# A change to a kernel

A Trainium2 kernel in Tile for eight cores. Each change is traced through the code before it is run; then its result is given, and at the end why.

## The inputs

From the reference program:

~~~python
D_MODEL = 1024
BATCH = 1
SEQ = 128
DEPTH = 2
DEC_BATCH = 1
DEC_SEQ = 1024
PAST_LEN = 128
GRID_W = 64
N_MIXERS = 2
EXPAND = 2
D_INNER = EXPAND * D_MODEL
N_HEADS = 8
HEAD_DIM = D_INNER // (2 * N_HEADS)
V_DIM = 2 * HEAD_DIM
AXIS_DIM = HEAD_DIM // 2
ROPE_BASE = 10000.0
N_FOURIER_GROUPS = 8
FOURIER_GROUP_DIM = D_INNER // N_FOURIER_GROUPS
N_FOURIER_LAYERS = (DEPTH + 1) // 2
N_ATTN_LAYERS = DEPTH // 2
Q_BLOCK = 128
EPS = 1e-6
LAMBDA_STD = 0.1
kernel_name = 'hybrid_fnet_diffattn_dit_step'
_drawn_inputs = setup_float32
def setup_float32(seed: int = 0) -> dict:
    key = jax.random.key(0)
    ks = jax.random.split(key, 19)
    nrm = jax.random.normal
    f32 = jnp.float32
    return {
        'x_prompt': nrm(ks[0], (BATCH, SEQ, D_MODEL), f32),
        'x_sample': nrm(ks[1], (DEC_BATCH, DEC_SEQ, D_MODEL), f32),
        'cache_k': nrm(ks[2], (DEC_BATCH, N_ATTN_LAYERS, PAST_LEN, N_HEADS, 2 * HEAD_DIM), f32),
        'cache_v': nrm(ks[3], (DEC_BATCH, N_ATTN_LAYERS, PAST_LEN, N_HEADS, V_DIM), f32),
        'c': nrm(ks[4], (DEC_BATCH, D_MODEL), f32),
        'c_ctx': nrm(ks[5], (D_MODEL,), f32),
        'norm_g': 1.0 + 0.01 * nrm(ks[6], (DEPTH, D_MODEL), f32),
        'w_ada': 0.5 * D_MODEL ** -0.5 * nrm(ks[7], (DEPTH, D_MODEL, 3 * D_MODEL), f32),
        'b_ada': 0.01 * nrm(ks[8], (DEPTH, 3 * D_MODEL), f32),
        'w_in_fourier': D_MODEL ** -0.5 * nrm(ks[9], (N_FOURIER_LAYERS, D_MODEL, 2 * D_INNER), f32),
        'w_out_fourier': D_INNER ** -0.5 * nrm(ks[10], (N_FOURIER_LAYERS, D_INNER, D_MODEL), f32),
        'w_in_attn': D_MODEL ** -0.5 * nrm(ks[11], (N_ATTN_LAYERS, D_MODEL, 4 * D_INNER), f32),
        'w_out_attn': D_INNER ** -0.5 * nrm(ks[12], (N_ATTN_LAYERS, D_INNER, D_MODEL), f32),
        'lam_q1': LAMBDA_STD * nrm(ks[13], (N_ATTN_LAYERS, HEAD_DIM), f32),
        'lam_k1': LAMBDA_STD * nrm(ks[14], (N_ATTN_LAYERS, HEAD_DIM), f32),
        'lam_q2': LAMBDA_STD * nrm(ks[15], (N_ATTN_LAYERS, HEAD_DIM), f32),
        'lam_k2': LAMBDA_STD * nrm(ks[16], (N_ATTN_LAYERS, HEAD_DIM), f32),
        'subln_g': 1.0 + 0.01 * nrm(ks[17], (N_ATTN_LAYERS, V_DIM), f32),
        'final_norm_g': 1.0 + 0.01 * nrm(ks[18], (D_MODEL,), f32),
    }
def setup_float32(seed=0):
    import zlib
    import numpy as np
    out = dict(_drawn_inputs(seed))
    spreads = {}
    factors = {'cache_k': 7.531,
     'cache_v': 6.55,
     'norm_g': 5.907,
     'b_ada': 4.032,
     'lam_q1': 64.0,
     'lam_k1': 64.0,
     'lam_q2': 7.231,
     'lam_k2': 7.907,
     'subln_g': 63.831,
     'final_norm_g': 32.638}
    for name, (base, spread) in spreads.items():
        noise = np.random.default_rng([zlib.crc32(name.encode()), seed]).standard_normal(out[name].shape)
        drawn = base * np.exp(spread * noise) if base else spread * noise
        out[name] = __import__('jax').numpy.asarray(drawn.astype(out[name].dtype))
    for name, factor in factors.items():
        out[name] = (out[name] * factor).astype(out[name].dtype)
    return out
def setup_inputs():
    return {k: jnp.asarray(v).astype(jnp.bfloat16) for k, v in setup_float32(0).items()}
~~~

## The kernel

This version passes the check below.

~~~python
import math
import numpy as np
import concourse.bass as bass
from concourse import mybir
G = [list(range(8))]
BF = mybir.dt.bfloat16
F16 = mybir.dt.float16
F32 = mybir.dt.float32
AF = mybir.ActivationFunctionType
OP = mybir.AluOpType
AX = mybir.AxisListType
EPS = 1e-6
LAM_INIT = 0.8 - 0.6 * math.exp(-0.3)
def input_shard_spec():
    eight = ("core_a", "core_b", "hbm")
    return {
        "w_ada": (None, None, eight),
        "cache_k": (None, None, None, eight, None),
        "cache_v": (None, None, None, eight, None),
    }
def _tables():
    c = np.arange(256)
    def cs(f, a, b, n):
        return f(2 * np.pi * ((a[:, None] * b[None, :]) % n) / n)
    kc = np.arange(129)
    cc = cs(np.cos, c, kc, 256)
    ss = cs(np.sin, c, kc, 256)
    tp = np.concatenate([cc, ss], 1) / 1024.0
    tm = np.concatenate([cc, -ss], 1) / 1024.0
    t = np.stack([tp, tm], 0).reshape(2, 2, 128, 258).transpose(2, 0, 1, 3)
    m = np.arange(512)
    n = np.arange(512)
    cn = cs(np.cos, m, n, 1024).reshape(4, 128, 512).transpose(1, 0, 2)
    sn = cs(np.sin, m, n, 1024).reshape(4, 128, 512).transpose(1, 0, 2)
    seq = np.stack([cn, sn], 1)
    mp = np.arange(128)
    sc = math.sqrt(1024.0 / 128.0)
    seqp = np.stack([cs(np.cos, mp, mp, 128) * sc, cs(np.sin, mp, mp, 128) * sc], 1)
    alt = ((-1.0) ** np.arange(514))[None, :]
    rows = np.repeat(np.arange(16), 64)
    cols = np.tile(np.arange(64), 16)
    inv = 10000.0 ** (-np.arange(0, 64, 2) / 64.0)
    ar, ac = rows[:, None] * inv, cols[:, None] * inv
    ang = np.concatenate([ar, ar, ac, ac], -1).T
    rope = np.stack([np.cos(ang), np.sin(ang)], 1)
    rot = np.zeros((128, 128))
    for a in (0, 64):
        for j in range(32):
            rot[a + 32 + j, a + j] = -1.0
            rot[a + j, a + 32 + j] = 1.0
    eye = np.eye(128)
    f16 = lambda x: np.ascontiguousarray(x).astype(np.float16)
    return dict(
        t=f16(t.reshape(128, -1)),
        seq=f16(seq.reshape(128, -1)),
        seqp=f16(seqp.reshape(128, -1)),
        alt=f16(alt),
        altc=f16(np.repeat(((-1.0) ** np.arange(128))[:, None], 2, 1)),
        rope=f16(rope.reshape(128, -1)),
        re=f16(np.concatenate([rot, eye], 1)),
        eye32=np.eye(128, dtype=np.float32),
    )
def kernel(tc, ins, outs):
    nc = tc.nc
    V, S, PE, PL, SP = nc.vector, nc.scalar, nc.tensor, nc.gpsimd, nc.sync
    T = {k: nc.inline_tensor(v, name="tab_" + k) for k, v in _tables().items()}
    from contextlib import ExitStack
    with ExitStack() as es:
        pool = es.enter_context(tc.sbuf_pool(name="main", bufs=1))
        p0g = tc.sbuf_pool(name="p0", bufs=1)
        p0 = p0g.__enter__()
        cst = p0.tile([128, 2, 8], BF, name="cst")
        S.dma_start(out=cst[:, 0, :], in_=ins["c_ctx"].rearrange("(p k) -> p k", k=8))
        S.dma_start(out=cst[:, 1, :], in_=ins["c"][0].rearrange("(p k) -> p k", k=8))
        re = pool.tile([128, 256], F16, name="re")
        S.dma_start(out=re[:], in_=T["re"][:, :])
        wada = [p0.tile([128, 8, 384], BF, name=f"wada{l}") for l in range(2)]
        SP.dma_start(out=wada[0][:], in_=ins["w_ada"][0].rearrange("(p k) c -> p k c", k=8))
        xs_ = ins["x_sample"][0].rearrange("(n t) c -> t n c", t=128)
        xt = p0.tile([128, 9, 1024], BF, name="xt")
        for a in (0, 2):
            SP.dma_start(out=xt[:, a : a + 2, :], in_=xs_[:, a : a + 2, :])
        rows = p0.tile([74, 128], BF, name="rows")
        S.dma_start(out=rows[0:16, :], in_=ins["norm_g"].rearrange("l (k p) -> (l k) p", p=128))
        S.dma_start(out=rows[16:64, :], in_=ins["b_ada"].rearrange("l (k p) -> (l k) p", p=128))
        S.dma_start(out=rows[64:72, :], in_=ins["final_norm_g"].rearrange("(k p) -> k p", p=128))
        S.dma_start(out=rows[72:74, :], in_=ins["subln_g"][0].rearrange("(k p) -> k p", p=128))
        pid = SP.partition_id()
        wf = p0.tile([128, 8, 512], BF, name="wf")
        wfi = ins["w_in_fourier"][0].rearrange("(k p) c -> p k c", p=128)
        SP.dma_start(out=wf[:, :, 0:256], in_=wfi[:, :, bass.ds(pid * 256, 256)])
        warm = pool.tile([128, 1], F32, name="warm")
        V.memset(warm[:], 0.0)
        S.activation(warm[:], warm[:], AF.Exp)
        rot, eye = re[:, 0:128], re[:, 128:256]
        eyeb = pool.tile([128, 128], BF, name="eyeb")
        V.tensor_copy(eyeb[:], eye)
        ones = pool.tile([128, 128], BF, name="ones")
        V.memset(ones[:], 1.0)
        epsb = pool.tile([128, 1], F32, name="epsb")
        V.memset(epsb[:], EPS)
        mhalf = pool.tile([128, 80], F32, name="mhalf")
        V.memset(mhalf[:], -0.5)
        ps1 = tc.psum_pool(name="ps1", bufs=8)
        psp = ps1.__enter__()
        def bank(dt=F32, shape=(128, 512)):
            return psp.tile(list(shape), dt, name="acc", tag="acc")
        def allgather(dst, src, stream=None, pat="R p f -> S p R f"):
            with tc.collective(replica_groups=G, shared_outs=[dst], sems=1, stream=stream) as cc:
                (r,) = cc.sems
                inc = cc.remote_dma_broadcast_einops(dst, src, remote_sem=r, repeat=pat)
                cc.wait_inc(r, inc, acquire=[dst])
        def alltoall(dst, src, stream=None, pat="R p S f -> S p R f"):
            with tc.collective(replica_groups=G, shared_outs=[dst], sems=1, stream=stream) as cc:
                (r,) = cc.sems
                inc = cc.remote_dma_broadcast_einops(dst, src, remote_sem=r, rearrange=pat)
                cc.wait_inc(r, inc, acquire=[dst])
        cth = p0.tile([128, 2, 8], F32, name="cth")
        S.activation(cth[:], cst[:], AF.Tanh, scale=0.5)
        chi = p0.tile([128, 8, 2], F16, name="chi")
        V.scalar_tensor_tensor(chi[:].rearrange("p k c -> p c k"), cth[:], 1.0, cst[:], op0=OP.add, op1=OP.mult)
        def ada(l):
            a_ps = bank(F32, (128, 6))
            for j in range(3):
                for k in range(8):
                    PE.matmul(
                        a_ps[:, 2 * j : 2 * j + 2], wada[l][:, k, j * 128 : (j + 1) * 128], chi[:, k, :],
                        start=(k == 0), stop=(k == 7),
                    )
            am = pool.tile([128, 6], F32, name=f"am{l}")
            V.tensor_scalar(am[:], a_ps[:], 0.5, None, OP.mult)
            aa = pool.tile([128, 8, 6], F32, name=f"aa{l}")
            allgather(aa[:], am[:])
            return aa
        def params(l, aa):
            m = pool.tile([128, 24, 2], F32, name=f"m{l}")
            V.tensor_tensor(
                m[:], aa[:].rearrange("p r (j c) -> p (r j) c", c=2),
                gT[:, 16 + 24 * l : 40 + 24 * l].unsqueeze(2).to_broadcast([128, 24, 2]), op=OP.add,
            )
            gn = pool.tile([128, 8, 2], F32, name=f"gn{l}")
            V.scalar_tensor_tensor(
                gn[:], m[:, 8:16, :], 1.0, gT[:, 8 * l : 8 * l + 8].unsqueeze(2).to_broadcast([128, 8, 2]),
                op0=OP.add, op1=OP.mult,
            )
            return m[:, 0:8, :], gn, m[:, 16:24, :]
        ss = pool.tile([128, 9], F32, name="ss")
        ms = pool.tile([128, 9], F32, name="ms")
        rvx = pool.tile([128, 9], F32, name="rvx")
        xnA = pool.tile([128, 5, 1024], F16, name="xnA", tag="gA")
        xnB = pool.tile([128, 4, 1024], F16, name="xnB", tag="gB")
        xn = [xnA[:, 0:2], xnA[:, 2:4], xnB[:, 0:2], xnB[:, 2:4], xnA[:, 4:5]]
        def normalize(g):
            t0, t1 = 2 * g, min(2 * g + 2, 9)
            for t in range(t0, t1):
                if t % 2 == 0:
                    sq = p0.tile([128, 1024], BF, name="sqa", tag="sqa", bufs=1)
                    S.activation(sq[:], xt[:, t, :], AF.Square, accum_out=ss[:, t : t + 1])
                else:
                    sq = p0.tile([128, 1024], BF, name="sqv", tag="sqv", bufs=1)
                    V.scalar_tensor_tensor(
                        sq[:], xt[:, t, :], 1.0, xt[:, t, :], op0=OP.mult, op1=OP.mult, accum_out=ss[:, t : t + 1]
                    )
            V.tensor_scalar(ms[:, t0:t1], ss[:, t0:t1], 1.0 / 1024, EPS, OP.mult, OP.add)
            PL.tensor_tensor(rvx[:, t0:t1], ms[:, t0:t1], mhalf[:, 0 : t1 - t0], op=OP.pow)
            for t in range(t0, t1):
                V.tensor_scalar(xn[g][:, t - t0, :], xt[:, t, :], rvx[:, t : t + 1], None, OP.mult)
        hAB = pool.tile([128, 2, 8, 512], F16, name="hAB", tag="hAB")
        hA, hB = hAB[:, 0], hAB[:, 1]
        hP = pool.tile([128, 8, 128], F16, name="hP", tag="hP", bufs=1)
        normalize(0)
        normalize(1)
        aa0 = ada(0)
        def hold(dst, after):
            PL.tensor_copy(dst, after)
        late = aa0[:, 7, 0:2]
        for a in (4, 6):
            hold(xt[:, a, 0:2], late)
            SP.dma_start(out=xt[:, a : a + 2, :], in_=xs_[:, a : a + 2, :])
        hold(wf[:, 0, 256:258], late)
        SP.dma_start(out=wf[:, :, 256:512], in_=wfi[:, :, bass.ds(pid * 256 + 2048, 256)])
        hold(xt[:, 8, 0:2], late)
        SP.dma_start(out=xt[:, 8, :], in_=ins["x_prompt"][0])
        tt = p0.tile([128, 2, 2, 258], F16, name="tt")
        hold(tt[:, 0, 0, 0:2], late)
        SP.dma_start(out=tt[:].rearrange("p a b c -> p (a b c)"), in_=T["t"][:, :])
        seq = p0.tile([128, 2, 4, 512], F16, name="seq")
        hold(seq[:, 0, 0, 0:2], late)
        SP.dma_start(out=seq[:].rearrange("p a b c -> p (a b c)"), in_=T["seq"][:, :])
        seqp = p0.tile([128, 2, 128], F16, name="seqp")
        hold(seqp[:, 0, 0:2], late)
        SP.dma_start(out=seqp[:].rearrange("p a b -> p (a b)"), in_=T["seqp"][:, :])
        alt = p0.tile([1, 514], F16, name="alt")
        hold(alt[:, 0:2], late[0:1])
        SP.dma_start(out=alt[:], in_=T["alt"][:, :])
        altc = p0.tile([128, 2], F16, name="altc")
        hold(altc[:, 0:2], late)
        SP.dma_start(out=altc[:], in_=T["altc"][:, :])
        hold(wada[1][:, 0, 0:2], late)
        SP.dma_start(out=wada[1][:], in_=ins["w_ada"][1].rearrange("(p k) c -> p k c", k=8))
        xa = p0.tile([80, 1024], BF, name="xa")
        xb = p0.tile([64, 1024], BF, name="xb")
        hold(xa[:, 0:2], late[0:80])
        SP.dma_start(out=xa[0:64, :], in_=ins["x_sample"][0][bass.ds(pid * 64, 64), :])
        SP.dma_start(out=xa[64:80, :], in_=ins["x_prompt"][0][bass.ds(pid * 16, 16), :])
        hold(xb[:, 0:2], late[0:64])
        for q in range(4):
            SP.dma_start(out=xb[16 * q : 16 * q + 16, :], in_=ins["x_sample"][0][bass.ds(pid * 16 + 512 + 128 * q, 16), :])
        wof = pool.tile([128, 16, 1024], BF, name="wof", tag="W32")
        for q in range(4):
            hold(wof[:, 4 * q, 0:2], late)
            SP.dma_start(out=wof[:, 4 * q : 4 * q + 4, :], in_=ins["w_out_fourier"][0].rearrange("(k p) c -> p k c", p=128)[:, 4 * q : 4 * q + 4, :])
        wa = pool.tile([128, 8, 4, 256], BF, name="wa", tag="W16")
        wai = ins["w_in_attn"][0].rearrange("(k p) c -> p k c", p=128)
        def load_wa(j, after):
            hold(wa[:, 0, j, 0:2], after)
            SP.dma_start(out=wa[:, :, j], in_=wai[:, :, bass.ds(pid * 256 + 2048 * j, 256)])
        rope = pool.tile([128, 2, 1024], F16, name="rope")
        hold(rope[:, 0, 0:2], late)
        SP.dma_start(out=rope[:].rearrange("p a b -> p (a b)"), in_=T["rope"][:, :])
        ck = pool.tile([128, 256], BF, name="ck")
        hold(ck[:, 0:2], late)
        SP.dma_start(out=ck[:], in_=ins["cache_k"][0, 0, :, 0, :])
        lamv = pool.tile([128, 4, 128], BF, name="lamv")
        hold(lamv[:, 0, 0:2], late)
        for j, nm in enumerate(("lam_q1", "lam_k1", "lam_q2", "lam_k2")):
            SP.dma_start(out=lamv[:, j, :], in_=ins[nm][0].partition_broadcast(128))
        subr = pool.tile([128, 256], BF, name="subr")
        hold(subr[:, 0:2], late)
        SP.dma_start(out=subr[:], in_=ins["subln_g"][0].partition_broadcast(128))
        eye32 = pool.tile([128, 128], F32, name="eye32")
        hold(eye32[:, 0:2], late)
        SP.dma_start(out=eye32[:], in_=T["eye32"][:, :])
        r_ps = bank(BF, (128, 74))
        PE.transpose(r_ps[:], rows[:], eyeb[0:74, 0:74])
        gT = pool.tile([128, 74], F32, name="gT")
        V.tensor_copy(gT[:], r_ps[:])
        par = [params(0, aa0)]
        def mod0(dst, k, src, cond, n):
            sh, gn, _ = par[0]
            if n == 1 or k % 2:
                S.activation(
                    dst[:, k, :], src, AF.Identity, scale=gn[:, k, cond : cond + 1], bias=sh[:, k, cond : cond + 1]
                )
            else:
                V.tensor_scalar(
                    dst[:, k, :], src, gn[:, k, cond : cond + 1], sh[:, k, cond : cond + 1], OP.mult, OP.add
                )
        def modulate0(dst, gs, cond):
            n = sum(2 if g < 4 else 1 for g in gs)
            for k in range(8):
                ps = bank(F16, (128, n, 128))
                for j in range(n):
                    PE.transpose(ps[:, j, :], xn[gs[j // 2]][:, j % 2, k * 128 : (k + 1) * 128], eye)
                mod0(dst, k, ps[:].rearrange("p a b -> p (a b)"), cond, n)
        modulate0(hA, (0, 1), 1)
        uT = p0.tile([128, 2, 512], F16, name="uT")
        uR = p0.tile([128, 2, 514], F16, name="uR")
        uP = p0.tile([128, 2, 128], F16, name="uP")
        gS = p0.tile([128, 2, 1024], F16, name="gS")
        gP = p0.tile([128, 2, 128], F16, name="gP")
        V.memset(uR[:, :, 0:1], 0.0)
        def silu2(dst, src, n, p):
            th = p.tile([128, 512], F16, name="th", tag="th", bufs=2)
            S.activation(th[:, :n], src, AF.Tanh, scale=0.5)
            V.scalar_tensor_tensor(dst, th[:, :n], 1.0, src, op0=OP.add, op1=OP.mult)
        def project0(ci, h):
            ps = bank()
            hh = (hA, hB)[h]
            for k in range(8):
                PE.matmul(ps[:], wf[:, k, ci * 128 : (ci + 1) * 128], hh[:, k, :], start=(k == 0), stop=(k == 7))
            if ci >= 2:
                silu2(gS[:, ci - 2, h * 512 : (h + 1) * 512], ps[:], 512, p0)
            elif h == 0:
                S.copy(uT[:, ci, :], ps[:])
            else:
                V.tensor_copy(uR[:, ci, 1:513], ps[:, ::-1])
        def project0p():
            psP = bank(F32, (128, 4, 128))
            for ci in range(4):
                for k in range(8):
                    PE.matmul(psP[:, ci, :], wf[:, k, ci * 128 : (ci + 1) * 128], hP[:, k, :], start=(k == 0), stop=(k == 7))
            V.tensor_copy(uP[:], psP[:, 0:2, :])
            silu2(gP[:].rearrange("p a b -> p (a b)"), psP[:, 2:4, :].rearrange("p a b -> p (a b)"), 256, p0)
        for ci in range(4):
            project0(ci, 0)
        normalize(2)
        normalize(3)
        modulate0(hB, (2, 3), 1)
        project0(0, 1)
        project0(1, 1)
        normalize(4)
        modulate0(hP, (4,), 0)
        project0p()
        x0T = pool.tile([128, 8, 144], F32, name="x0T")
        NT = (80, 64)
        OFF = (0, 80)
        def transpose_x0(h, src):
            n = NT[h]
            p2 = bank(BF, (128, 8, n))
            for k in range(8):
                PE.transpose(p2[:, k, :], src[:, k * 128 : (k + 1) * 128], eyeb[:n, :n])
            S.copy(x0T[:, :, OFF[h] : OFF[h] + n], p2[:])
        lp = pool.tile([128, 2, 128], F32, name="lp")
        V.tensor_tensor(lp[:, 0], lamv[:, 0], lamv[:, 1], op=OP.mult)
        V.tensor_tensor(lp[:, 1], lamv[:, 2], lamv[:, 3], op=OP.mult)
        ls = pool.tile([128, 2], F32, name="ls")
        V.tensor_reduce(ls[:], lp[:], AX.X, OP.add)
        le = pool.tile([128, 2], F32, name="le")
        S.activation(le[:], ls[:], AF.Exp)
        nlam = pool.tile([128, 1], F32, name="nlam")
        V.tensor_tensor(nlam[:], le[:, 1:2], le[:, 0:1], op=OP.subtract)
        V.tensor_scalar(nlam[:], nlam[:], -LAM_INIT, None, OP.add)
        A = p0.tile([128, 4, 512], F16, name="A")
        def spread(dst, src, parts):
            sv = src.rearrange("p (a b) -> p a b", a=2)
            dv = dst.rearrange("p (a b) -> p a b", a=4)
            V.tensor_copy(dv[:parts, 0:4:2, :], sv[:parts, :, 0:128])
            S.copy(dv[:parts, 1:4:2, :], sv[:parts, :, 128:0:-1])
        def channel_dft():
            for i in range(4):
                ps = bank(F32, (128, 258))
                for ct in range(2):
                    PE.matmul(ps[:], uT[:, ct, 128 * i : 128 * i + 128], tt[:, 0, ct, :], start=(ct == 0), stop=False)
                for ct in range(2):
                    PE.matmul(ps[:], uR[:, ct, 128 * i : 128 * i + 128], tt[:, 1, ct, :], start=False, stop=(ct == 1))
                spread(A[:, i, :], ps[:], 128)
            ps = bank(F32, (1, 258))
            for ct in range(2):
                PE.matmul(ps[:], uR[:, ct, 512:513], tt[:, 0, ct, :], start=(ct == 0), stop=(ct == 1))
            spread(Am[:], ps[:], 1)
            ps = bank(F32, (128, 258))
            for ct in range(2):
                PE.matmul(ps[:], uP[:, ct, :], tt[:, 0, ct, :], start=(ct == 0), stop=(ct == 1))
            spread(AP_[:], ps[:], 128)
        Am = p0.tile([1, 512], F16, name="Am")
        AP_ = p0.tile([128, 512], F16, name="AP_")
        channel_dft()
        P1, P2, Q1, Q2 = bank(), bank(), bank(), bank()
        for b_, (ps, c0, cs_) in enumerate(((Q1, 256, 1), (P1, 0, 0), (Q2, 384, 1), (P2, 128, 0))):
            for i in range(4):
                PE.matmul(ps[:], A[:, i, c0 : c0 + 128], seq[:, cs_, i, :], start=(i == 0), stop=(cs_ == 1 and i == 3))
            if cs_ == 0:
                PE.matmul(ps[:], Am[:, c0 : c0 + 128], alt[:, 0:512], start=False, stop=True)
        pm = bank(F32, (128, 2))
        for j in range(2):
            for i in range(4):
                PE.matmul(pm[:, j : j + 1], A[:, i, 128 * j : 128 * j + 128], altc[:, 0:1], start=(i == 0), stop=False)
            PE.matmul(pm[:, j : j + 1], Am[:, 128 * j : 128 * j + 128], alt[:, 0:1], start=False, stop=True)
        fP, fQ = bank(F32, (128, 2, 128)), bank(F32, (128, 2, 128))
        for j in range(2):
            PE.matmul(fP[:, j, :], AP_[:, 128 * j : 128 * j + 128], seqp[:, 0, :], start=True, stop=True)
            PE.matmul(fQ[:, j, :], AP_[:, 256 + 128 * j : 384 + 128 * j], seqp[:, 1, :], start=True, stop=True)
        project0(2, 1)
        project0(3, 1)
        transpose_x0(0, xa)
        transpose_x0(1, xb)
        oA = p0.tile([128, 8, 2, 80], F16, name="oA")
        oB = p0.tile([128, 8, 2, 64], F16, name="oB")
        qs = p0.tile([128, 2, 512], F16, name="qs")
        qP = p0.tile([128, 2, 128], F16, name="qP")
        S.copy(qP[:], fQ[:])
        dP = p0.tile([128, 2, 128], F16, name="dP")
        V.tensor_tensor(dP[:, 0], fP[:, 0], qP[:, 0], op=OP.subtract)
        V.tensor_tensor(dP[:, 1], fP[:, 1], qP[:, 1], op=OP.add)
        for j in range(2):
            V.tensor_tensor(
                oA[:, :, j, 64:80], dP[:, j].rearrange("p (r t) -> p r t", r=8),
                gP[:, j].rearrange("p (r t) -> p r t", r=8), op=OP.mult,
            )
        S.copy(qs[:, 0], Q1[:])
        S.copy(qs[:, 1], Q2[:])
        d = p0.tile([128, 2, 512], F16, name="d")
        e = p0.tile([128, 2, 512], F16, name="e")
        for j, ps in enumerate((P1, P2)):
            V.tensor_tensor(d[:, j], ps[:], qs[:, j], op=(OP.subtract, OP.add)[j])
            V.tensor_tensor(
                oA[:, :, j, 0:64], d[:, j].rearrange("p (r t) -> p r t", r=8),
                gS[:, j, 0:512].rearrange("p (r t) -> p r t", r=8), op=OP.mult,
            )
        rA = p0.tile([128, 8, 160], F16, name="rA")
        alltoall(rA[:], oA[:].rearrange("p s j t -> p s (j t)"), "x")
        for j in (1, 0, 2):
            load_wa(j, rA[:, 7, 0:2])
        for j, ps in enumerate((P1, P2)):
            V.tensor_copy(e[:, j, 0:1], pm[:, j : j + 1])
            V.tensor_tensor(e[:, j, 1:512], ps[:, 511:0:-1], qs[:, j, 511:0:-1], op=(OP.add, OP.subtract)[j])
            V.tensor_tensor(
                oB[:, :, j, :].rearrange("p r (q t) -> p q r t", q=4), e[:, j].rearrange("p (q r t) -> p q r t", q=4, r=8),
                gS[:, j, 512:1024].rearrange("p (q r t) -> p q r t", q=4, r=8), op=OP.mult,
            )
        rB = p0.tile([128, 8, 128], F16, name="rB")
        alltoall(rB[:], oB[:].rearrange("p s j t -> p s (j t)"), "y")
        load_wa(3, rB[:, 7, 0:2])
        par.append(params(1, ada(1)))
        x1T = pool.tile([128, 8, 144], F32, name="x1T")
        h1m = [pool.tile([128, 8, 80], F16, name="h1A"), pool.tile([128, 8, 64], F16, name="h1B")]
        h1g = [pool.tile([128, 8, 640], F16, name="hgA", tag="gA"), pool.tile([128, 8, 512], F16, name="hgB", tag="gB")]
        ones32 = pool.tile([80, 128], F32, name="ones32")
        V.memset(ones32[:], 1.0)
        SEG = {0: (0, 80, ((0, 64, 1), (64, 80, 0))), 1: (80, 64, ((0, 64, 1),)), 2: (80, 48, ((0, 48, 1),)), 3: (128, 16, ((0, 16, 1),))}
        def outproj(ch, ct, w, src, gate, xin, xout, sq, getbank):
            off, n, parts = SEG[ch]
            r = src[:].rearrange("p r (j t) -> p (r j) t", j=2)
            ps = getbank(F32, (128, n))
            for k in range(16):
                PE.matmul(ps[:], w[:, k, ct * 128 : (ct + 1) * 128], r[:, k, :], start=(k == 0), stop=(k == 15))
            for a, b, cond in parts:
                V.scalar_tensor_tensor(
                    xout[:, ct, off + a : off + b], ps[:, a:b], gate[:, ct, cond : cond + 1],
                    xin[:, ct, off + a : off + b], op0=OP.mult, op1=OP.add,
                )
            S.activation(sq[:, ct, 0:n], xout[:, ct, off : off + n], AF.Square)
        def rstd(ch, sq, getbank, p):
            n = SEG[ch][1]
            st = getbank(F32, (80, 1))
            for k in range(8):
                PE.matmul(st[:n], sq[:, k, 0:n], ones[:, 0:1], start=(k == 0), stop=(k == 7))
            ms = p.tile([80, 1], F32, name="oms1", tag="oms1", bufs=2)
            S.activation(ms[:n], st[:n], AF.Sqrt, bias=epsb[:n], scale=1.0 / 1024)
            rv = p.tile([80, 1], F32, name="orv1", tag="orv1", bufs=2)
            V.reciprocal(rv[:n], ms[:n])
            return rv
        wsq = pool.tile([128, 1], F32, name="wsq")
        V.tensor_scalar(wsq[:], gS[:, 1, 1023:1024], 0.0, 1.0, OP.mult, OP.add)
        S.activation(wsq[:], wsq[:], AF.Sqrt)
        gt1 = par[1][2]
        for h, src in enumerate((rA, rB)):
            n = NT[h]
            sqx = pool.tile([128, 8, 80], BF, name="sqx", tag="sqx", bufs=2)
            for ct in range(8):
                outproj(h, ct, wof, src, par[0][2], x0T, x1T, sqx, bank)
            rv = rstd(h, sqx, bank, pool)
            dv = pool.tile([80, 80], F32, name="dv", tag="dv", bufs=2)
            V.tensor_scalar(dv[:n, :n], eye[:n, :n], rv[:n], None, OP.mult)
            bc = bank(F32, (128, n))
            PE.matmul(bc[:], ones32[:n, :], dv[:n, :n], start=True, stop=True)
            for q in range(2):
                V.tensor_tensor(
                    h1m[h][:, 4 * q : 4 * q + 4], x1T[:, 4 * q : 4 * q + 4, OFF[h] : OFF[h] + n],
                    bc[:].unsqueeze(1).to_broadcast([128, 4, n]), op=OP.mult,
                )
            allgather(h1g[h][:], h1m[h][:].rearrange("p k t -> p (k t)"), "xy"[h])
            if h == 1:
                S.activation(wsq[:], wsq[:], AF.Exp)
        p0g.__exit__(None, None, None)
        p1 = es.enter_context(tc.sbuf_pool(name="p1", bufs=1, reuse_waits="tile"))
        getbank = [bank]
        def bank2(dt=F32, shape=(128, 512)):
            return getbank[0](dt, shape)
        vt = p1.tile([128, 9, 256], BF, name="vt")
        SP.dma_start(out=vt[:, 8, :], in_=ins["cache_v"][0, 0, :, 0, :])
        woa = pool.tile([128, 16, 1024], BF, name="woa", tag="W32")
        hAB = pool.tile([128, 2, 8, 512], F16, name="hAB1", tag="hAB")
        hA, hB = hAB[:, 0], hAB[:, 1]
        hP = pool.tile([128, 8, 128], F16, name="hP", tag="hP", bufs=1)
        def modulate1(dst, src, cond, split=False):
            sh, gn, _ = par[1]
            for k in range(8):
                o = dst[:, k, :].rearrange("p (r t) -> p r t", r=8)
                i = src[:, :, k, :]
                if split:
                    o = dst[:, k, :].rearrange("p (q r t) -> p r q t", q=4, r=8)
                    i = i.rearrange("p r (q t) -> p r q t", q=4)
                if k % 3 == 1:
                    S.activation(
                        o, i, AF.Identity, scale=gn[:, k, cond : cond + 1], bias=sh[:, k, cond : cond + 1]
                    )
                else:
                    V.tensor_scalar(
                        o, i, gn[:, k, cond : cond + 1], sh[:, k, cond : cond + 1], OP.mult, OP.add
                    )
        hgA = h1g[0][:].rearrange("p r (k t) -> p r k t", k=8)
        hgB = h1g[1][:].rearrange("p r (k t) -> p r k t", k=8)
        modulate1(hA, hgA[:, :, :, 0:64], 1)
        kT = p1.tile([128, 2, 1152], F16, name="kT")
        qT = p1.tile([128, 2, 1024], F16, name="qT")
        kP = p1.tile([128, 2, 128], F16, name="kP")
        qPr = p1.tile([128, 2, 128], F16, name="qPr")
        vP = p1.tile([128, 256], BF, name="vP")
        sg = p1.tile([128, 9, 256], BF, name="sg")
        kvo = p1.tile([128, 512], BF, name="kvo")
        SC = 128.0 ** -0.5
        subs = p1.tile([128, 256], F32, name="subs")
        PL.tensor_scalar(subs[:], subr[:], 0.5 * (1.0 - LAM_INIT), None, OP.mult)
        ckh = p1.tile([128, 256], F16, name="ckh")
        V.tensor_copy(ckh[:], ck[:])
        ckp = bank2(F16, (128, 2, 128))
        for c in range(2):
            PE.transpose(ckp[:, c, :], ckh[:, c * 128 : (c + 1) * 128], eye)
        V.tensor_copy(kT[:, :, 1024:1152], ckp[:])
        pending = []
        def flush():
            while pending:
                pending.pop(0)()
        def project_qk(h, which, c):
            src = (hA, hB)[h]
            dst = (qT, kT)[which]
            ps = bank2()
            for k in range(8):
                PE.matmul(ps[:], wa[:, k, which, c * 128 : (c + 1) * 128], src[:, k, :], start=(k == 0), stop=(k == 7))
            raw = p1.tile([128, 512], F16, name="raw", tag="raw", bufs=3)
            S.activation(raw[:], ps[:], AF.Copy, scale=(SC if which == 0 else 1.0))
            sl = slice(h * 512, h * 512 + 512)
            xc = p1.tile([128, 512], F16, name="xc", tag="xc", bufs=3)
            xs = p1.tile([128, 512], F16, name="xs", tag="xs", bufs=3)
            V.tensor_tensor(xs[:], raw[:], rope[:, 1, sl], op=OP.mult)
            V.tensor_tensor(xc[:], raw[:], rope[:, 0, sl], op=OP.mult)
            flush()
            def finish():
                p2 = bank2()
                PE.matmul(p2[:], rot, xs[:], start=True, stop=True)
                V.tensor_tensor(dst[:, c, sl], p2[:], xc[:], op=OP.add)
            pending.append(finish)
        def project_vg(i, lhs):
            ps = bank2()
            for k in range(8):
                PE.matmul(ps[:], lhs(k), wa[:, k, 2:4, :].rearrange("p a b -> p (a b)"), start=(k == 0), stop=(k == 7))
            th = p1.tile([128, 256], F16, name="tg", tag="tg", bufs=2)
            S.activation(th[:], ps[:, 256:512], AF.Tanh, scale=0.5)
            if i == 8:
                V.tensor_copy(vP[:], ps[:, 0:256])
                V.tensor_copy(kvo[:, 256:512], ps[:, 0:256])
            else:
                V.tensor_copy(vt[:, i, :], ps[:, 0:256])
            s2 = p1.tile([128, 256], F16, name="s2", tag="s2", bufs=2)
            V.scalar_tensor_tensor(s2[:], th[:], 1.0, ps[:, 256:512], op0=OP.add, op1=OP.mult)
            PL.tensor_tensor(sg[:, i, :], s2[:], subs[:], op=OP.mult)
            flush()
        aoA = p1.tile([128, 8, 2, 80], BF, name="aoA")
        aoB = [p1.tile([128, 8, 2, 48], BF, name="aoB1"), p1.tile([128, 8, 2, 16], BF, name="aoB2")]
        st_ = {}
        def region(i, c):
            if i == 8:
                return st_["ps8"][:, c, :]
            return sbig[c][:, 0:1152]
        def scores(i, c):
            if not 0 <= i <= 8:
                return
            if i == 8:
                if c == 0:
                    st_["ps8"] = bank2(F32, (128, 2, 128))
                PE.matmul(region(i, c), qPr[:, c, :], kP[:, c, :], start=True, stop=True)
            else:
                jobs = ((0, 512, 0), (512, 512, 512), (1024, 128, 1024))
                for a, n, ka in jobs:
                    PE.matmul(
                        region(i, c)[:, a : a + n], qT[:, c, i * 128 : (i + 1) * 128], kT[:, c, ka : ka + n],
                        start=True, stop=True,
                    )
            nm = p1.tile([128, 1], F32, name="nm", tag="nm", bufs=4)
            V.tensor_reduce(nm[:], region(i, c), AX.X, OP.max, negate=True)
            st_[("nm", i, c)] = nm
        def expo(i, c):
            if not 0 <= i <= 8:
                return
            w = 128 if i == 8 else 1152
            p = p1.tile([128, 1152], BF, name="p", tag="p", bufs=4)
            z = p1.tile([128, 1], F32, name="z", tag="z", bufs=6)
            S.activation(p[:, 0:w], region(i, c), AF.Exp, bias=st_.pop(("nm", i, c))[:], accum_out=z[:])
            st_[("p", i, c)] = (p, z)
        def diag(i, c):
            if not 0 <= i <= 8:
                return
            p, z = st_[("p", i, c)]
            r = p1.tile([128, 1], F32, name="r", tag="r", bufs=6)
            V.reciprocal(r[:], z[:])
            dg = p1.tile([128, 128], BF, name="dg", tag="dg", bufs=5)
            PL.tensor_scalar(dg[:], eyeb[:], r[:], 1.0 if c == 0 else nlam[:], OP.mult, OP.mult)
            st_[("d", i, c)] = (p, dg)
        def combine(i, part):
            if not 0 <= i <= 8:
                return
            nt = 1 if i == 8 else 9
            (p0_, d0), (p1_, d1) = st_[("d", i, 0)], st_[("d", i, 1)]
            if part == 0:
                st_[("a", i)] = p1.tile([128, 9, 128], BF, name="aT", tag="aT", bufs=2)
            aT = st_[("a", i)]
            a, b = 4 * part, min(4 * part + 4, nt)
            ps = bank2(F32, (128, 4, 128))
            for t in range(a, b):
                PE.matmul(ps[:, t - a, :], p0_[:, t * 128 : (t + 1) * 128], d0[:], start=True, stop=False)
                PE.matmul(ps[:, t - a, :], p1_[:, t * 128 : (t + 1) * 128], d1[:], start=False, stop=True)
            S.copy(aT[:, a:b, :], ps[:, 0 : b - a, :])
        def value(i):
            if not 0 <= i <= 8:
                return
            nt = 1 if i == 8 else 9
            aT = st_.pop(("a", i))
            o = bank2(F32, (128, 256))[:]
            for t in range(nt):
                PE.matmul(o, aT[:, t, :], vP[:] if i == 8 else vt[:, t, :], start=(t == 0), stop=(t == nt - 1))
            st_[("o", i)] = o
        def head_out(i):
            if not 0 <= i <= 8:
                return
            o = st_.pop(("o", i))
            sq = p1.tile([128, 256], BF, name="osq", tag="osq", bufs=2)
            ss = p1.tile([128, 1], F32, name="oss", tag="oss", bufs=4)
            S.activation(sq[:], o, AF.Square, accum_out=ss[:])
            og = p1.tile([128, 256], BF, name="og", tag="og", bufs=3)
            V.tensor_tensor(og[:], o, sg[:, i, :], op=OP.mult)
            ms = p1.tile([128, 1], F32, name="oms", tag="oms", bufs=4)
            V.tensor_scalar(ms[:], ss[:], 1.0 / 256, EPS, OP.mult, OP.add)
            rv = p1.tile([128, 1], F32, name="orv", tag="orv", bufs=4)
            PL.tensor_tensor(rv[:], ms[:], mhalf[:, 0:1], op=OP.pow)
            dr = p1.tile([128, 128], BF, name="dr", tag="dr", bufs=3)
            (V if i == 7 else PL).tensor_scalar(dr[:], eyeb[:], rv[:], None, OP.mult)
            st_[("g", i)] = og, dr
        def store(i):
            if not 0 <= i <= 8:
                return
            og, dr = st_.pop(("g", i))
            tp = bank2(F32, (128, 2, 128))
            for j in range(2):
                PE.matmul(tp[:, j, :], og[:, j * 128 : (j + 1) * 128], dr[:], start=True, stop=True)
            if i == 8:
                V.tensor_copy(aoA[:, :, :, 64:80], tp[:].rearrange("p j (r t) -> p r j t", r=8))
            elif i < 4:
                V.tensor_copy(aoA[:, 2 * i : 2 * i + 2, :, 0:64], tp[:].rearrange("p j (r t) -> p r j t", r=2))
            else:
                q = (i - 4) % 3
                V.tensor_copy(
                    aoB[i // 7][:, :, :, 16 * q : 16 * q + 16], tp[:].rearrange("p j (r t) -> p r j t", r=8)
                )
        for which in (1, 0):
            for c in range(2):
                project_qk(0, which, c)
        modulate1(hP, hgA[:, :, :, 64:80], 0)
        psP = bank2(F32, (128, 4, 128))
        for which in range(2):
            for c in range(2):
                for k in range(8):
                    PE.matmul(
                        psP[:, 2 * which + c, :], wa[:, k, which, c * 128 : (c + 1) * 128], hP[:, k, :], start=(k == 0), stop=(k == 7),
                    )
        flush()
        S.activation(qPr[:], psP[:, 0:2, :], AF.Copy, scale=SC)
        V.tensor_copy(kP[:], psP[:, 2:4, :])
        project_vg(8, lambda k: hP[:, k, :])
        kpn = bank2(F16, (128, 256))
        for c in range(2):
            PE.transpose(kpn[:, c * 128 : (c + 1) * 128], kP[:, c, :], eye)
        V.tensor_copy(kvo[:, 0:256], kpn[:])
        for i in range(2):
            project_vg(i, lambda k, i=i: hA[:, k, i * 128 : (i + 1) * 128])
        for c in range(2):
            scores(8, c)
            expo(8, c)
            diag(8, c)
        for i in range(2, 4):
            project_vg(i, lambda k, i=i: hA[:, k, i * 128 : (i + 1) * 128])
        combine(8, 0)
        value(8)
        head_out(8)
        modulate1(hB, hgB, 1, True)
        for c in range(2):
            project_qk(1, 1, c)
        store(8)
        flush()
        for q in range(4):
            hold(woa[:, 4 * q, 0:2], hB[:, 7, 0:2])
            SP.dma_start(out=woa[:, 4 * q : 4 * q + 4, :], in_=ins["w_out_attn"][0].rearrange("(k p) c -> p k c", p=128)[:, 4 * q : 4 * q + 4, :])
        kvg = pool.tile([128, 8, 512], BF, name="kvg", tag="gA")
        allgather(kvg[:], kvo[:])
        SP.dma_start(out=outs[2][0, 0], in_=kvg[:, :, 0:256])
        SP.dma_start(out=outs[3][0, 0], in_=kvg[:, :, 256:512])
        ps1.__exit__(None, None, None)
        ps2 = es.enter_context(tc.psum_pool(name="ps2", bufs=1, reuse_waits="tile"))
        getbank[0] = lambda dt, shape: ps2.tile(list(shape), dt, name="b2", tag="b2", bufs=2)
        sbig = [ps2.tile([128, 1536], F32, name=f"s{c}") for c in range(2)]
        scores(0, 0)
        scores(0, 1)
        expo(0, 0)
        diag(0, 0)
        expo(0, 1)
        scores(1, 0)
        for i in range(4):
            project_vg(4 + i, lambda k, i=i: hB[:, k, i * 128 : (i + 1) * 128])
        for c in range(2):
            project_qk(1, 0, c)
        flush()
        ar = [p1.tile([128, 8, 2 * SEG[c][1]], BF, name=f"ar{c}") for c in (0, 2, 3)]
        ao = [aoA, aoB[0], aoB[1]]
        x2T = p1.tile([128, 8, 144], F32, name="x2T")
        sq2 = [p1.tile([128, 8, SEG[c][1]], BF, name=f"sq2{c}") for c in (0, 2, 3)]
        todo = []
        def exchange(z):
            alltoall(ar[z][:], ao[z][:].rearrange("p s j t -> p s (j t)"), "xyx"[z])
        def project_out(z, cts, gb=None):
            for ct in cts:
                outproj((0, 2, 3)[z], ct, woa, ar[z], gt1, x1T, x2T, sq2[z], gb or bank2)
        def spare(dt, shape):
            spare.n += 1
            j, c = spare.n % 3, (spare.n // 3) % spare.both
            return sbig[c][:, 512 * j : 512 * j + shape[1]]
        spare.n, spare.both = 0, 1
        def project_out_small(z):
            off, n, _ = SEG[(0, 2, 3)[z]]
            r = ar[z][:].rearrange("p r (j t) -> p (r j) t", j=2)
            sl = slice(off, off + n)
            tm = p1.tile([128, 8, n], F32, name=f"tm{z}")
            for q in range(2):
                ps = spare(F32, (128, 4 * n)).rearrange("p (c t) -> p c t", c=4)
                cs_ = slice(4 * q, 4 * q + 4)
                for c in range(4):
                    ct = 4 * q + c
                    for k in range(16):
                        PE.matmul(ps[:, c, :], woa[:, k, ct * 128 : (ct + 1) * 128], r[:, k, :], start=(k == 0), stop=(k == 15))
                V.tensor_tensor(tm[:, cs_], ps, gt1[:, cs_, 1:2].to_broadcast([128, 4, n]), op=OP.mult)
                V.tensor_tensor(x2T[:, cs_, sl], tm[:, cs_], x1T[:, cs_, sl], op=OP.add)
                S.activation(sq2[z][:, cs_], x2T[:, cs_, sl], AF.Square)
        def final(z):
            ch = (0, 2, 3)[z]
            off, n, _ = SEG[ch]
            rv = rstd(ch, sq2[z], spare, p1)
            y = p1.tile([80, 1024], BF, name=f"y{z}")
            xf = p1.tile([128, 8, 80], F32, name="xf", tag="xf", bufs=2)
            V.tensor_tensor(
                xf[:, :, :n], x2T[:, :, off : off + n], gT[:, 64:72].unsqueeze(2).to_broadcast([128, 8, n]), op=OP.mult
            )
            for q in range(2):
                tp = spare(F32, (80, 512)).rearrange("p (a b) -> p a b", a=4)
                for k in range(4):
                    PE.transpose(tp[:n, k, :], xf[:, 4 * q + k, :n], eye32[:])
                if q == 0:
                    V.tensor_scalar(y[:n, 0:512], tp[:n].rearrange("p a b -> p (a b)"), rv[:n], None, OP.mult)
                else:
                    S.activation(y[:n, 512:1024], tp[:n].rearrange("p a b -> p (a b)"), AF.Copy, scale=rv[:n])
            yg = (pool, pool, p1)[z].tile([80, 8, 1024], BF, name=f"yg{z}", tag=("W16", "hAB", "yg")[z])
            allgather(yg[:n], y[:n], (None, "y", "x")[z])
            if z == 0:
                SP.dma_start(out=outs[1][0][0:512].rearrange("(r t) c -> t r c", t=64), in_=yg[0:64])
                SP.dma_start(out=outs[0][0].rearrange("(r t) c -> t r c", t=16), in_=yg[64:80])
            else:
                for q in range(n // 16):
                    r0 = 512 + 128 * (q if z == 1 else 3)
                    SP.dma_start(
                        out=outs[1][0][r0 : r0 + 128].rearrange("(r t) c -> t r c", t=16), in_=yg[16 * q : 16 * q + 16]
                    )
        def warm_sqrt():
            w = p1.tile([128, 1], F32, name="wsq2")
            V.tensor_scalar(w[:], st_[("p", 7, 1)][1][:], 0.0, 1.0, OP.mult, OP.add)
            S.activation(w[:], w[:], AF.Sqrt)
        E = mybir.EngineType
        with tc.manual_schedule(engines={E.PE, E.Activation, E.DVE, E.Pool}):
            for i in range(9):
                cur = i if i < 8 else -1
                nxt = i + 1 if i < 7 else -1
                extra = {6: (0, 3), 7: (3, 8)}.get(i, (0, 0))
                extra = list(range(*extra))
                def fill():
                    if extra:
                        project_out(0, [extra.pop(0)], spare)
                diag(cur, 1)
                head_out(i - 1)
                scores(nxt, 1)
                expo(nxt, 0)
                diag(nxt, 0)
                combine(cur, 0)
                combine(cur, 1)
                fill()
                scores(i + 2 if i < 6 else -1, 0)
                combine(cur, 2)
                expo(nxt, 1)
                if i == 6:
                    warm_sqrt()
                fill()
                store(i - 1)
                value(cur)
                while extra:
                    fill()
                if i == 4:
                    exchange(0)
                if i == 7:
                    exchange(1)
        spare.both = 2
        exchange(2)
        final(0)
        project_out_small(1)
        project_out_small(2)
        final(1)
        final(2)
~~~

## The check

Each version is built for the chip and then run in the instruction-level simulator with its race detector on. The run must end, and the outputs must be finite and agree with the reference within bounds. A version can fail by a data race, a semaphore race, a deadlock, NaN or inf, wrong values, a read of memory that it has not written, or a refusal by the build. The simulator fills memory that was never written with NaN and refuses most reads of bytes that still belong to an earlier tile. Tile gives a tile its slot at its first write; tiles of one tag take their slots in the order in which the code first writes them, while other ready work may be reordered; a deadlock over slots is found when the kernel is built.

## Change 1, to the kernel above

~~~diff
--- before.py
+++ after.py
@@ -58,7 +58,6 @@
         altc=f16(np.repeat(((-1.0) ** np.arange(128))[:, None], 2, 1)),
         rope=f16(rope.reshape(128, -1)),
         re=f16(np.concatenate([rot, eye], 1)),
-        eye32=np.eye(128, dtype=np.float32),
     )
 def kernel(tc, ins, outs):
     nc = tc.nc
@@ -228,9 +227,6 @@
         subr = pool.tile([128, 256], BF, name="subr")
         hold(subr[:, 0:2], late)
         SP.dma_start(out=subr[:], in_=ins["subln_g"][0].partition_broadcast(128))
-        eye32 = pool.tile([128, 128], F32, name="eye32")
-        hold(eye32[:, 0:2], late)
-        SP.dma_start(out=eye32[:], in_=T["eye32"][:, :])
         r_ps = bank(BF, (128, 74))
         PE.transpose(r_ps[:], rows[:], eyeb[0:74, 0:74])
         gT = pool.tile([128, 74], F32, name="gT")
@@ -601,11 +597,16 @@
             og = p1.tile([128, 256], BF, name="og", tag="og", bufs=3)
             V.tensor_tensor(og[:], o, sg[:, i, :], op=OP.mult)
             ms = p1.tile([128, 1], F32, name="oms", tag="oms", bufs=4)
-            V.tensor_scalar(ms[:], ss[:], 1.0 / 256, EPS, OP.mult, OP.add)
             rv = p1.tile([128, 1], F32, name="orv", tag="orv", bufs=4)
-            PL.tensor_tensor(rv[:], ms[:], mhalf[:, 0:1], op=OP.pow)
             dr = p1.tile([128, 128], BF, name="dr", tag="dr", bufs=3)
-            (V if i == 7 else PL).tensor_scalar(dr[:], eyeb[:], rv[:], None, OP.mult)
+            if i in (6, 7):
+                S.activation(ms[:], ss[:], AF.Sqrt, bias=epsb[:], scale=1.0 / 256)
+                V.reciprocal(rv[:], ms[:])
+                V.tensor_scalar(dr[:], eyeb[:], rv[:], None, OP.mult)
+            else:
+                V.tensor_scalar(ms[:], ss[:], 1.0 / 256, EPS, OP.mult, OP.add)
+                PL.tensor_tensor(rv[:], ms[:], mhalf[:, 0:1], op=OP.pow)
+                PL.tensor_scalar(dr[:], eyeb[:], rv[:], None, OP.mult)
             st_[("g", i)] = og, dr
         def store(i):
             if not 0 <= i <= 8:
@@ -666,7 +667,8 @@
         SP.dma_start(out=outs[2][0, 0], in_=kvg[:, :, 0:256])
         SP.dma_start(out=outs[3][0, 0], in_=kvg[:, :, 256:512])
         ps1.__exit__(None, None, None)
-        ps2 = es.enter_context(tc.psum_pool(name="ps2", bufs=1, reuse_waits="tile"))
+        ps2g = tc.psum_pool(name="ps2", bufs=1, reuse_waits="tile")
+        ps2 = ps2g.__enter__()
         getbank[0] = lambda dt, shape: ps2.tile(list(shape), dt, name="b2", tag="b2", bufs=2)
         sbig = [ps2.tile([128, 1536], F32, name=f"s{c}") for c in range(2)]
         scores(0, 0)
@@ -690,18 +692,13 @@
         def project_out(z, cts, gb=None):
             for ct in cts:
                 outproj((0, 2, 3)[z], ct, woa, ar[z], gt1, x1T, x2T, sq2[z], gb or bank2)
-        def spare(dt, shape):
-            spare.n += 1
-            j, c = spare.n % 3, (spare.n // 3) % spare.both
-            return sbig[c][:, 512 * j : 512 * j + shape[1]]
-        spare.n, spare.both = 0, 1
         def project_out_small(z):
             off, n, _ = SEG[(0, 2, 3)[z]]
             r = ar[z][:].rearrange("p r (j t) -> p (r j) t", j=2)
             sl = slice(off, off + n)
             tm = p1.tile([128, 8, n], F32, name=f"tm{z}")
             for q in range(2):
-                ps = spare(F32, (128, 4 * n)).rearrange("p (c t) -> p c t", c=4)
+                ps = bank2(F32, (128, 4, n))[:]
                 cs_ = slice(4 * q, 4 * q + 4)
                 for c in range(4):
                     ct = 4 * q + c
@@ -713,20 +710,17 @@
         def final(z):
             ch = (0, 2, 3)[z]
             off, n, _ = SEG[ch]
-            rv = rstd(ch, sq2[z], spare, p1)
+            rv = rstd(ch, sq2[z], bank2, p1)
             y = p1.tile([80, 1024], BF, name=f"y{z}")
-            xf = p1.tile([128, 8, 80], F32, name="xf", tag="xf", bufs=2)
+            xf = p1.tile([128, 8, 80], BF, name="xf", tag="xf", bufs=2)
             V.tensor_tensor(
                 xf[:, :, :n], x2T[:, :, off : off + n], gT[:, 64:72].unsqueeze(2).to_broadcast([128, 8, n]), op=OP.mult
             )
-            for q in range(2):
-                tp = spare(F32, (80, 512)).rearrange("p (a b) -> p a b", a=4)
-                for k in range(4):
-                    PE.transpose(tp[:n, k, :], xf[:, 4 * q + k, :n], eye32[:])
-                if q == 0:
-                    V.tensor_scalar(y[:n, 0:512], tp[:n].rearrange("p a b -> p (a b)"), rv[:n], None, OP.mult)
-                else:
-                    S.activation(y[:n, 512:1024], tp[:n].rearrange("p a b -> p (a b)"), AF.Copy, scale=rv[:n])
+            tp = bank2(BF, (80, 8, 128))
+            for k in range(8):
+                PE.transpose(tp[:n, k, :], xf[:, k, :n], eyeb[:])
+            V.tensor_scalar(y[:n, 0:512], tp[:n, 0:4].rearrange("p a b -> p (a b)"), rv[:n], None, OP.mult)
+            S.activation(y[:n, 512:1024], tp[:n, 4:8].rearrange("p a b -> p (a b)"), AF.Copy, scale=rv[:n])
             yg = (pool, pool, p1)[z].tile([80, 8, 1024], BF, name=f"yg{z}", tag=("W16", "hAB", "yg")[z])
             allgather(yg[:n], y[:n], (None, "y", "x")[z])
             if z == 0:
@@ -744,38 +738,40 @@
             S.activation(w[:], w[:], AF.Sqrt)
         E = mybir.EngineType
         with tc.manual_schedule(engines={E.PE, E.Activation, E.DVE, E.Pool}):
-            for i in range(9):
-                cur = i if i < 8 else -1
-                nxt = i + 1 if i < 7 else -1
-                extra = {6: (0, 3), 7: (3, 8)}.get(i, (0, 0))
-                extra = list(range(*extra))
-                def fill():
-                    if extra:
-                        project_out(0, [extra.pop(0)], spare)
-                diag(cur, 1)
+            for i in range(7):
+                nxt = i + 1
+                diag(i, 1)
                 head_out(i - 1)
                 scores(nxt, 1)
                 expo(nxt, 0)
                 diag(nxt, 0)
-                combine(cur, 0)
-                combine(cur, 1)
-                fill()
+                if i == 5:
+                    exchange(0)
+                combine(i, 0)
+                combine(i, 1)
                 scores(i + 2 if i < 6 else -1, 0)
-                combine(cur, 2)
+                combine(i, 2)
                 expo(nxt, 1)
-                if i == 6:
-                    warm_sqrt()
-                fill()
                 store(i - 1)
-                value(cur)
-                while extra:
-                    fill()
-                if i == 4:
-                    exchange(0)
-                if i == 7:
-                    exchange(1)
-        spare.both = 2
-        exchange(2)
+                value(i)
+            warm_sqrt()
+            ps2g.__exit__(None, None, None)
+            ps3 = es.enter_context(tc.psum_pool(name="ps3", bufs=1, reuse_waits="tile"))
+            getbank[0] = lambda dt, shape: ps3.tile(list(shape), dt, name="b3", tag="b3", bufs=8)
+            project_out(0, range(0, 3))
+            diag(7, 1)
+            head_out(6)
+            for part in range(3):
+                combine(7, part)
+            project_out(0, range(3, 4))
+            store(6)
+            value(7)
+            exchange(1)
+            project_out(0, range(4, 6))
+            head_out(7)
+            store(7)
+            exchange(2)
+            project_out(0, range(6, 8))
         final(0)
         project_out_small(1)
         project_out_small(2)
~~~

### Trace

1. Diff, in order.
   - Table `eye32`, its tile and its load go.
   - `head_out` takes ACT `Sqrt` plus DVE `reciprocal` for i = 6 and 7, and puts `dr` on DVE for both.
   - `ps2` is entered by hand as `ps2g`.
   - `spare` goes. `project_out_small` and `final` use `bank2`.
   - `xf` becomes BF, and one BF PSUM tile `tp` (80, 8, 128) replaces two F32 ones.
   - The loop runs i = 0..6 and `exchange(0)` moves to i = 5. Then come `warm_sqrt`, the exit of `ps2`, and `ps3` with tag `b3`, bufs 8.
   - The tail for tile 7 is written out with `project_out` pieces, `exchange(1)` and `exchange(2)`.

2. Removed names. `eye32` was read only in `final`, which now reads `eyeb`. That is a BF copy of `eye` in `pool`, written at the start. `ones32` is a separate tile. `spare` has no caller left: `rstd` gets `bank2`, and `project_out` falls back to `gb or bank2`. No dangling name remains.

3. `head_out(6)` and `head_out(7)`. `ms` = sqrt(ss/256 + 1e-6), with `epsb` memset to EPS on 128 partitions, then `rv` = 1/ms. The old path was (ss/256 + EPS)^-0.5, the same value. `ms` and `rv` are [128,1] F32 in SBUF, legal for both engines. `dr` is read by `store` on PE. `head_out(5)` runs at i = 6 on the pow branch, so all nine tiles have a writer.

4. Loop ranges. i = 0 does diag(0,1), scores(1,1), expo(1,0), combine(0), scores(2,0), expo(1,1), value(0). i = 5 reaches scores(7,0). i = 6 does scores(7,1), expo(7,0), diag(7,0), expo(7,1), store(5), value(6). The tail has diag(7,1), head_out(6), combine(7), store(6), value(7), head_out(7), store(7). Nothing is missing and each `st_` key exists before it is popped. `warm_sqrt` reads z of (7,1), set by the last `expo`.

5. Exchanges. `aoA` holds store(8) and stores 0..3. store(3) runs at i = 4, before `exchange(0)` at i = 5. `aoB[0]` holds stores 4, 5 and 6, and `exchange(1)` follows store(6). `aoB[1]` holds store(7), and `exchange(2)` follows it. Streams x, y, x are kept. PE's wait for `ar[0]` in `project_out(0, range(0, 3))` needs only sends issued at i = 5, which no core places behind that wait. No cycle between cores.

6. PSUM size. `ps2` has s0 and s1 at 1536 × 4 = 6144 bytes, three banks each, plus two `b2` banks, so 8. `ps3` has 8 slots of one bank, and opens after `ps2` closes. The largest tile is `tp` at 8 × 128 × 2 = 2048 bytes, exactly one bank. The small projection takes 4 × 48 × 4 = 768 bytes. All fit.

7. What crosses the exit of `ps2`? `value(6)` stores `o`, a `b2` tile, in `st_[("o", 6)]`. `head_out(6)` reads it on ACT and DVE after the exit and after three `b3` tiles. Could a `b3` tile overwrite it, or wait on it in a circle? First writes in `ps2` are s0, s1, then `b2`, which suggests banks 0-2, 3-5 and 6-7. `b2` uses: four `project_vg`, two projections and two finishes make 8; i = 0 adds 4; i = 1..6 add 5 each, so 42. With alternating slots `o` is the 42nd, in the second slot, bank 7.

8. `b3` by first write: P0..P2 take banks 0-2, combine(7) takes 3-5, P3 takes 6, store(6) takes 7. The writer on bank 7 is `store(6)`, whose operands `og` and `dr` come from the DVE read of `o` and, through `ss`, from the ACT read of it. So its write follows both reads by data alone. Bank 6 last held the store(5) tile, read by a DVE copy issued before the exit.

9. Had `o` lain in banks 0-2, P0..P2 would wait for `head_out(6)`, which in the manual ACT order stands behind the P squares, a circle. The first-write order puts s0 there instead, and s0 needs only `expo(7,0)`. s1 in banks 3-5 needs `expo(7,1)`. Both are ahead on ACT. Whether the builder objects to a read through a closed pool is not shown by these lines. Tile derives a release from all accessors, which would include the late one.

10. Later `b3` slots: value(7) reuses bank 0 after P0's DVE work; P4 and P5 take 1 and 2; store(7) takes 3 after the first combine copy; P6 and P7 take 4 and 5; `rstd` takes 6 and `tp` 7. Each awaited reader stands earlier in its engine's order. `aT` has two buffers and value(6) is already issued, so combine(7) has a slot.

11. `final`: is the transpose legal? Input `xf` BF, identity BF, output BF, as a transpose needs. Each run is 128 elements at a 256-byte offset. The Trainium skill's PSUM page says of transposes of 1- or 2-byte elements that pairs land right for aligned even runs and that they never accumulate, so eight in a bank are safe. DVE and ACT both read `tp`; same-bank accesses of two engines are serialised by Tile. `rstd` reads st[:n] with n ≤ 80, inside its (80,1) tile.

12. Precision. `xf` is rounded to BF, about 0.4 percent at most, then scaled and rounded to BF again in `y`, which was BF already. The sum of squares comes from `x2T`, not `xf`. That is a small addition to an existing rounding. In `project_out_small`, groups c = 0..3 close one after another on disjoint columns, so clearing bits harms none.

13. Weighing. Indices, exchanges, dtypes and bank counts close. The riskiest access is the read of `o` in `head_out(6)` after `ps2g.__exit__`. It is closed by `store(6)` being the first `b3` writer of that bank and depending on `og` and `dr`. The residual doubt is slot placement, which would show as a deadlock. The forecast is a pass.

Verdict before the run: it passes the check (chance of passing: 66 in 100).

### Result

The version deadlocked.

~~~text
concourse.bass_interp.DeadlockException: Deadlock detected!
Core 0, ins I-2069, BassTilePoolBoundary (release boundary of pool ps2) from kernel.py::758 deadlocked waiting for instruction I-2139, InstActivation from kernel.py::596 to complete in instruction I-2069
Core 0, ins I-2069, BassTilePoolBoundary (release boundary of pool ps2) from kernel.py::758 deadlocked waiting for instruction I-2141, InstTensorTensor from kernel.py::598 to complete in instruction I-2069
Core 0, ins I-2069, BassTilePoolBoundary (release boundary of pool ps2) from kernel.py::758 deadlocked waiting for instruction I-3126, BassTileRelease from test.py::544 to start in instruction I-2069
Core 0, ins I-2070, BassTilePoolBoundary (alloc boundary of pool ps3) from kernel.py::759 deadlocked waiting for instruction I-2069, BassTilePoolBoundary (release boundary of pool ps2) from kernel.py::758 to start in instruction I-2070
Core 0, ins I-2074, InstMatmult from kernel.py::403 deadlocked waiting for instruction I-2070, BassTilePoolBoundary (alloc boundary of pool ps3) from kernel.py::759 to complete in instruction I-2074
Core 0, ins I-2075, InstMatmult from kernel.py::403 deadlocked waiting for instruction I-2070, BassTilePoolBoundary (alloc boundary of pool ps3) from kernel.py::759 to complete in instruction I-2075
Core 0, ins I-2075, InstMatmult from kernel.py::403 deadlocked waiting for instruction I-2074, InstMatmult from kernel.py::403 to start in instruction I-2075
Core 0, ins I-2076, InstMatmult from kernels/tile_own_a1cd0a18202
~~~

## Trying a fix

I-2069, the release boundary at `ps2g.__exit__`, waits for I-2139 (line 596, the `AF.Square` of `o`), I-2141 (line 598, `og`) and release I-3126, likely that of `o`. Both reads belong to `head_out(6)`, which follows `project_out(0, range(0, 3))`. The PE writes of that call, from line 403 (I-2074, I-2075), wait for I-2070, the allocation boundary of `ps3`, which waits for I-2069. In the manual ACT and DVE orders the squares and x2T writes of those projections precede `head_out(6)`, closing the circle; bank placement, weighed in steps 7 to 9, does not matter. The report is cut at I-2076. The added early exit set it off. A repair must put every access to `ps2` before the exit; only `head_out(6)` lies behind it, and moving it keeps eight `b3` slots.

~~~diff
--- before.py
+++ after.py
@@ -756,4 +756,5 @@
                 value(i)
             warm_sqrt()
+            head_out(6)
             ps2g.__exit__(None, None, None)
             ps3 = es.enter_context(tc.psum_pool(name="ps3", bufs=1, reuse_waits="tile"))
@@ -761,5 +762,4 @@
             project_out(0, range(0, 3))
             diag(7, 1)
-            head_out(6)
             for part in range(3):
                 combine(7, part)
~~~

Both reads of `o` now stand ahead of the projections on ACT and DVE and need only `value(6)`, already issued on PE, so the boundary can complete. `head_out(6)` writes no PSUM, and `og` has three slots, so no new slot wait arises; `dr` still precedes `store(6)`. The scores, the store(5) tile and the combine tiles have their readers before the exit. The remaining risks are a hidden fault in the eight `b3` slots or the BF transposes, and the rounding of `xf`. A pass is likelier. Chance of passing: 86 in 100.

The patched version passed the check.

The run confirms that moving `head_out(6)` ahead of the exit removes the circle and that eight `b3` slots suffice; the patched version was not run on a chip. The patch cures the fault for the check. It gives up running the first three projections ahead of `head_out(6)`. "A repair must put every access to `ps2` before the exit" is too strong: the printed edges require those reads only ahead of work that waits for `ps3`.

## Why change 1 failed

The rule comes from the message: a pool's release boundary waits for the accessors of its tiles, including those traced after the exit. It closes a circle when, in an engine's kept order, such a reader stands behind work that needs the next pool on the same bytes. The kernel before the change held `ps2` open to the end through `es.enter_context`, so no boundary stood between `value(6)` and `head_out(6)`.

On a chip. The build stops while the instructions are being ordered, so no program exists and nothing reaches a chip.

The trace in hindsight. Steps 8 and 9 went wrong. Step 7 rightly saw that `head_out(6)` reads `o` after the exit, but steps 8 and 9 asked which bank each `b3` tile takes, as if `reuse_waits="tile"` left no pool-wide wait. Step 9 noted "Tile derives a release from all accessors, which would include the late one" and did not follow that edge. Step 13 closed on the same bank argument.

In the first kernel `ps1.__exit__` comes after `store(8)` and before `ps2` is entered, with no `ps1` tile read later. Whether the boundary waits for late readers is builder behaviour, named only by the message.

Step 7's count of 42 holds: 8, plus 4 at i = 0, plus 5 for each of i = 1 to 6. But the bank numbers drawn from it are unproven.

To carry over. When a pool is closed and another opened inside a manual schedule, list every handle kept from the old pool and check that none of its readers waits, by data or by its engine's kept order, for work that needs the new pool. Tracing each reader before the exit and ahead of that work on its engine is one plain way to get this.
